# A change to a kernel

A Trainium2 kernel in Tile for eight cores. Each change is traced through the code before it is run; then its result is given, and at the end why.

## The inputs

From the reference program:

~~~python
D_MODEL = 2048
BATCH = 1
SEQ = 256
DEPTH = 1
GRID_W = 64
CTX_LEN = 256
RWKV_HEADS = 16
RWKV_HEAD_DIM = 64
RWKV_WIDTH = RWKV_HEADS * RWKV_HEAD_DIM
DECAY_LORA = 96
ICL_LORA = 96
GATE_LORA = 64
RWKV_GN_EPS = 64e-5
GLA_HEADS = 4
GLA_KEY_DIM = 128
GLA_VAL_DIM = 256
GLA_QK_WIDTH = GLA_HEADS * GLA_KEY_DIM
GLA_V_WIDTH = GLA_HEADS * GLA_VAL_DIM
GLA_GATE_LORA = 16
GLA_TAU = 16.0
GLA_CHUNK = 64
GLA_NORM_EPS = 1e-5
D_FF_RAW = -(-8 * D_MODEL // 3)
D_FF = -(-D_FF_RAW // 256) * 256
NORM_EPS = 1e-6
RWKV_SPLITS = (RWKV_WIDTH, RWKV_WIDTH, RWKV_WIDTH, DECAY_LORA, DECAY_LORA, ICL_LORA, ICL_LORA, GATE_LORA)
GLA_SPLITS = (GLA_QK_WIDTH, GLA_QK_WIDTH, GLA_V_WIDTH, GLA_V_WIDTH, GLA_GATE_LORA, GLA_GATE_LORA)
RWKV_IN = sum(RWKV_SPLITS)
MIX_IN = RWKV_IN + sum(GLA_SPLITS)
N_IN = MIX_IN + 2 * D_MODEL
kernel_name = 'hybrid_rwkv7_gla_gated_dit_block'
~~~

The reference program's inputs, by name, type and shape, before any split over the cores:

~~~text
x: bfloat16 [1, 256, 2048]
c: bfloat16 [1, 2048]
ctx: bfloat16 [1, 256, 2048]
c_ctx: bfloat16 [2048]
ada_w: bfloat16 [1, 2048, 12288]
ada_b: bfloat16 [1, 12288]
norm_pre_mix: bfloat16 [1, 2048]
norm_post_mix: bfloat16 [1, 2048]
norm_pre_ffn: bfloat16 [1, 2048]
norm_post_ffn: bfloat16 [1, 2048]
w_in: bfloat16 [1, 2048, 10720]
shift_mu: bfloat16 [1, 3520]
rwkv_w0: bfloat16 [1, 2, 1024]
rwkv_w2: bfloat16 [1, 2, 96, 1024]
rwkv_a0: bfloat16 [1, 2, 1024]
rwkv_a2: bfloat16 [1, 2, 96, 1024]
rwkv_g2: bfloat16 [1, 64, 1024]
rwkv_k_k: bfloat16 [1, 1024]
rwkv_k_a: bfloat16 [1, 1024]
rwkv_r_k: bfloat16 [1, 16, 64]
rwkv_ln_g: bfloat16 [1, 1024]
rwkv_ln_b: bfloat16 [1, 1024]
w_rwkv_up: bfloat16 [1, 1024, 2048]
gla_alpha_up: bfloat16 [1, 2, 16, 512]
gla_alpha_b: bfloat16 [1, 2, 512]
gla_norm_g: bfloat16 [1, 1024]
w_gla_up: bfloat16 [1, 1024, 2048]
w_out: bfloat16 [1, 2048, 2048]
ffn_w_gate: bfloat16 [1, 2048, 5632]
ffn_w_up: bfloat16 [1, 2048, 5632]
ffn_w_down: bfloat16 [1, 5632, 2048]
~~~

## The kernel

This version passes the check below. Parts that the changes do not touch are left out, as marked.

~~~python
import ml_dtypes
import numpy as np
import concourse.bass as bass
from concourse import mybir
GROUPS = [list(range(8))]
AF = mybir.ActivationFunctionType
OP = mybir.AluOpType
BF = mybir.dt.bfloat16
F32 = mybir.dt.float32
EXP_HALF = float(np.exp(-0.5))
def input_shard_spec():
    e = ("core_a", "core_b", "hbm")
    h = ("core_a", "core_b")
    return {
        "rwkv_w0": (None, None, e), "rwkv_a0": (None, None, e),
        "rwkv_w2": (None, None, None, e), "rwkv_a2": (None, None, None, e),
        "rwkv_g2": (None, None, e),
        "rwkv_k_k": (None, e), "rwkv_k_a": (None, e), "rwkv_ln_g": (None, e), "rwkv_ln_b": (None, e),
        "rwkv_r_k": (None, e, None),
        "w_rwkv_up": (None, None, e), "w_gla_up": (None, None, e), "w_out": (None, e, None),
        "ffn_w_gate": (None, None, e), "ffn_w_up": (None, None, e), "ffn_w_down": (None, e, None),
        "gla_alpha_up": (None, None, None, h), "gla_alpha_b": (None, None, h), "gla_norm_g": (None, e),
# ... lines 23 to 57 left out
def kernel(tc, ins, outs):
    nc = tc.nc
    V, S, T, Q = nc.vector, nc.scalar, nc.tensor, nc.gpsimd
    ds = bass.ds
    ins = {k: v[:] for k, v in ins.items()}
# ... lines 63 to 72 left out
    with tc.sbuf_pool(name="wpool", bufs=1) as wp, tc.sbuf_pool(name="tmp", bufs=1) as tp, \
# ... lines 74 to 78 left out
        def sb(shape, dt, name):
            size = int(np.prod(shape[1:])) * (2 if dt == BF else 4)
            if size <= 256:
                return tp.tile(shape, dt, name=name)
            cls = 512
            while cls < size:
                cls *= 2
            for odd in (544, 1056):
                if odd - 32 < size <= odd:
                    cls = odd
            if size > 512 * 10 and cls - size > 2048:
                cls = size
            q = pool_free.setdefault(cls, [])
            if q:
                tag = q.pop(0)
            else:
                pool_n[cls] = pool_n.get(cls, 0) + 1
                tag = f"c{cls}_{pool_n[cls]}"
            t_ = tp.tile(shape, dt, name=name, tag=tag)
            tile_tag[id(t_)] = (cls, tag, t_)
            return t_
        def free(*tiles):
            for t_ in tiles:
                cls, tag, _ = tile_tag.pop(id(t_))
                pool_free[cls].append(tag)
        def wt(shape, name):
            return wp.tile(shape, BF, name=name, tag="w", bufs=11)
        def acc(name):
            return pp.tile([128, 512], F32, name=name, tag="acc", bufs=2)
        def sm(name, dt=F32, n=512):
            return pp.tile([128, n], dt, name=name, tag="sm", bufs=6)
        alln = [0]
        def anyps(name):
            alln[0] += 1
            return acc(name) if alln[0] % 4 == 0 else sm(name)
        SYNC = mybir.DependencyInfo(mybir.DependencyClass.Sync, mybir.DependencyReason.DATA)
        def gate(ins_, after):
            if after is not None:
                tc.add_manual_dep(ins_.ins, after.ins.name, SYNC, reason="gate")
        load_gate = [None]
        def ld_(out, in_):
            r = nc.sync.dma_start(out=out, in_=in_)
            gate(r, load_gate[0])
            return r
        def mm(out, lhsT, rhs, start=True, stop=True):
            return T.matmul(out, lhsT, rhs, start=start, stop=stop)
        def tt(out, a, b, op, eng=None):
            (eng or V).tensor_tensor(out, a, b, op=op)
        def ts(out, a, s1, s2, o0, o1, eng=None):
            (eng or V).tensor_scalar(out, a, s1, s2, op0=o0, op1=o1)
        def ts1(out, a, s1, o0, eng=None):
            (eng or V).tensor_scalar(out, a, s1, None, op0=o0)
        def stt(out, a, s, b, o0, o1):
            V.scalar_tensor_tensor(out, a, s, b, op0=o0, op1=o1)
        def act(out, a, f, scale=1.0, bias=0.0, **kw):
            S.activation(out, a, f, bias=bias, scale=scale, **kw)
        def bc(ap, n):
            return ap.unsqueeze(2).broadcast_to([ap.shape[0], ap.shape[1], n])
        class Exchanges:
            def __init__(self, dsts, n):
                self.cm = tc.collective(replica_groups=GROUPS, shared_outs=dsts, sems=n)
                self.cc = self.cm.__enter__()
                self.n = 0
            def send(self, dst, src, **kw):
                rs = self.cc.sems[self.n]
                self.n += 1
                inc = self.cc.remote_dma_broadcast_einops(dst, src, remote_sem=rs, **kw)
                self.cc.wait_inc(rs, inc, acquire=[dst])
            def close(self):
                self.cm.__exit__(None, None, None)
# ... lines 149 to 162 left out
        def C(name, rows=slice(0, 128)):
            a, b = coff[name]
            return cst[rows, a:b]
        rows = {}
        nrow = {}
        def prm_rows(tile_, name, n, src, eng=None, cols=slice(0, 128)):
            key = id(tile_)
            a = nrow.get(key, 0)
            nrow[key] = a + n
            rows[name] = (tile_, a)
            if eng == "sp":
                ld_(tile_[a:a + n, cols], src)
            else:
                (eng or nc.gpsimd).dma_start(out=tile_[a:a + n, cols], in_=src)
# ... lines 177 to 192 left out
        L = sb([128, 8, 512], BF, "L")
# ... lines 194 to 232 left out
        def pc(name, j=0, n=1):
            tile_, a = rows[name]
            return (prmA if tile_ is prA else prmB if tile_ is prB else prmC)[:, a + j:a + j + n]
        def ada_cols(ws, name, lo, hi, ps=None):
            n = len(ws)
            for k in range(lo, hi):
                for s_, w in enumerate(ws):
                    for t in range(2):
                        o = (s_ * 2 + t) * 2
                        T.matmul(ps[:, o:o + 2], w[:, k, t * 128:(t + 1) * 128], cT[:, k, :],
                                 start=(k == 0 and o == 0), stop=(k == 15 and o == n * 4 - 2))
# ... lines 244 to 275 left out
        def dcols(n):
            a = dn[0]
            dn[0] += n
            return dcol[:, a:a + n]
# ... lines 280 to 308 left out
        def sq_act(k, a, b, c):
            act(sqj[:, a:b], xt[k // 2][:, k % 2, a:b], AF.Square, accum_out=ssx[:, k, c:c + 1])
        def sq_dve(k, a, b, c):
            xh = xt[k // 2][:, k % 2, a:b]
            V.scalar_tensor_tensor(sqv[:, 0:b - a], xh, 1.0, xh, op0=OP.mult, op1=OP.mult, accum_out=ssx[:, k, c:c + 1])
        def rs_(k):
            ts(rsx[:, k:k + 1], ssx[:, k, 0:1], ssx[:, k, 1:2], 1.0 / 2048, OP.add, OP.mult)
            Q.tensor_scalar(rsx[:, k:k + 1], rsx[:, k:k + 1], 1e-6, None, op0=OP.add)
            tt(rsx[:, k:k + 1], rsx[:, k:k + 1], mhalf[:, 0:1], OP.pow, Q)
        def scale_(k):
            ts1(xt[k // 2][:, k % 2, :], xt[k // 2][:, k % 2, :], rsx[:, k:k + 1], OP.mult)
        hTs = [wt([128, 8, 512], "hTa"), wt([128, 8, 512], "hTb")]
        def hTk(k, a, b):
            return hTs[k // 8][:, k % 8, a:b]
        tps = {}
        def trans(j, kg):
            ps = sm(f"xtp{j}{kg}", BF, 1024)
            for kq in range(4):
                k = 4 * kg + kq
                for t in range(2):
                    T.transpose(ps[:, kq * 256 + t * 128:kq * 256 + (t + 1) * 128], xt[j][:, t, k * 128:(k + 1) * 128], ident)
            tps[j, kg] = ps
        def evac(j, k, eng):
            o, i_ = hTk(k, j * 256, (j + 1) * 256), tps[j, k // 4][:, (k % 4) * 256:(k % 4 + 1) * 256]
            if eng == "V":
                ts(o, i_, s1[:, j, k:k + 1], b1[:, j, k:k + 1], OP.mult, OP.add)
            else:
                act(o, i_, AF.Identity, scale=s1[:, j, k:k + 1], bias=b1[:, j, k:k + 1])
# ... lines 337 to 383 left out
        def proj_k(ps, w, ks, lo=0, n=512):
            for k in ks:
                T.matmul(ps[:, 0:n], w[:, k, :], hTk(k, lo, lo + n), start=(k == 0), stop=(k == 15))
# ... lines 387 to 447 left out
        HP = (slice(0, 64), slice(64, 128))
        def mask(d, j):
            a = coff["masks"][0] + (d * 8 + j) * 64
            return cst[:, a:a + 64]
        def mask_b(d, j, n):
            return mask(d, j).unsqueeze(1).broadcast_to([128, n, 64])
        def c64(ap):
            return ap.rearrange("p (c t) -> p c t", t=64)
        def permuted(ap):
            return ap.rearrange("p (c r) -> p r c", r=4)
        def nat(ap):
            return ap.rearrange("p (r c) -> p r c", r=4)
        def col_rsqrt(ps_ap, n, name, mul, add, maxv=None):
            c_ = sb([128, n], F32, name + "c")
            if maxv is None:
                ts(c_[:], ps_ap, mul, add, OP.mult, OP.add)
            else:
                ts1(c_[:], ps_ap, maxv, OP.max)
            o = sb([128, n], F32, name + "r")
            tt(o[:], c_[:], mhalf[:, 0:n], OP.pow, Q)
            return o
        def shift_a(ps, name, col, segs):
            S.copy(pads[name][:, :, 1:257], ps[:, 0:segs * 256].rearrange("p (s t) -> p s t", t=256))
        def shift_b(cen, name, col, segs):
            pd = pads[name]
            sm_ = sb([128, segs, 256], BF, name + "sum")
            cen = sb([128, segs, 256], BF, name + "cen")
            tt(sm_[:], pd[:, :, 0:256], pd[:, :, 2:258], OP.add)
            ts1(cen[:], pd[:, :, 1:257], omu[:, col:col + 1], OP.mult)
            ts1(sm_[:], sm_[:], hmu[:, col:col + 1], OP.mult)
            out = sb([128, segs * 256], BF, name + "mix")
            tt(out[:].rearrange("p (s t) -> p s t", t=256), sm_[:], cen[:], OP.add)
            free(pd, cen, sm_)
            return out
        def tok64_mm(src, name):
            ps = sm(name + "ps")
            for c in range(8):
                for h in HP:
                    mm(ps[h, c * 64:(c + 1) * 64], src[h, c * 64:(c + 1) * 64], ident[h, h])
            return ps
        def tok64(src, name):
            ps = tok64_mm(src, name)
            o = sb([128, 512], BF, name)
            S.copy(o[:], ps[:])
            return o
        def blockmm(out, lhs, rhs, chunks, start=True, stop=True, oo=0, ro=0):
            for c in chunks:
                for h in HP:
                    mm(out[h, (c - oo) * 64:(c - oo + 1) * 64], lhs[h, c * 64:(c + 1) * 64],
                       rhs[h, (c - ro) * 64:(c - ro + 1) * 64], start=start, stop=stop)
# ... lines 498 to 500 left out
        proj_k(kps, wA[:, 1], range(16))
        kcen = shift_a(kps, "k", 1, 2)
        km = shift_b(kcen, "k", 1, 2)
        ptp4 = sm("ptp4", BF, 1024)
        T.transpose(ptp4[:, 0:64], prC[:], ident[0:64, 0:64])
# ... lines 506 to 508 left out
        act(sqk[:], km[:], AF.Square, scale=pc("k_k"))
        vps = acc("p_v")
        proj_k(vps, wB[:, 0], range(8))
        ps = sm("kss")
        for t in range(4):
            mm(ps[:, 2 * t:2 * t + 2], sqk[:, t * 128:(t + 1) * 128], C("headind"))
        rn = col_rsqrt(ps[:, 0:8], 8, "rn", None, None, 1e-24)
        proj_k(vps, wB[:, 0], range(8, 10))
        free(lo)
        dirs = [dict(), dict()]
        def tw_(d):
            tw = sb([48, 2, 512], BF, f"d{d}tw")
            act(tw[:], L[0:48, 2 * d:2 * d + 2, :], AF.Tanh)
            dirs[d]["tw"] = tw
        def zw(d):
            ps = sm(f"d{d}zw")
            for s_ in range(2):
                mm(ps[:], w2t[:, d, s_, :], dirs[d]["tw"][:, s_, :], start=(s_ == 0), stop=(s_ == 1))
            ld = sb([128, 512], F32, f"d{d}ld")
            act(ld[:], ps[:], AF.Tanh, scale=0.5, bias=hw0[:, d:d + 1])
            dirs[d]["ld"] = ld
            free(dirs[d]["tw"])
        def za(d):
            ps = sm(f"d{d}za")
            for s_ in range(2):
                mm(ps[:], a2t[:, d, s_, :], L[0:48, 4 + 2 * d + s_, :], start=(s_ == 0), stop=(s_ == 1))
            tha = sb([128, 512], BF, f"d{d}tha")
            act(tha[:], ps[:], AF.Tanh, scale=0.5, bias=ha0[:, d:d + 1])
            an = sb([128, 512], BF, f"d{d}an")
            ts(an[:], tha[:], -0.5, -0.5, OP.mult, OP.add, Q)
            dirs[d].update(tha=tha, an=an)
        def be0_(d):
            be0 = sb([128, 512], BF, f"d{d}be0")
            tt(be0[:], kk[:], dirs[d]["an"][:], OP.mult)
            dirs[d]["be0"] = be0
            free(dirs[d]["an"])
        def scan_(d):
            ld = dirs[d]["ld"]
            ts(ld[:], ld[:], -0.5 * EXP_HALF, -0.5 * EXP_HALF, OP.mult, OP.add)
            b = sb([128, 512], F32, f"d{d}b")
            if d == 0:
                V.tensor_tensor_scan(b[:], reset[:], ld[:], 0.0, op0=OP.mult, op1=OP.add)
            else:
                V.tensor_tensor_scan(b[:, ::-1], reset[:], ld[:, ::-1], 0.0, op0=OP.mult, op1=OP.add)
            dirs[d]["b"] = b
        def exps(d):
            D = dirs[d]
            lo_, hi_ = (1, 65) if d == 0 else (0, 64)
            Ep, b = Eps[d], D["b"]
            act(Ep[:, :, lo_:hi_], c64(b[:]), AF.Exp)
            Em = sb([128, 512], BF, f"d{d}Em")
            act(Em[:], b[:], AF.Exp, scale=-1.0)
            Wc = sb([128, 8], F32, f"d{d}Wc")
            act(Wc[:], c64(b[:])[:, :, 63 if d == 0 else 0], AF.Exp)
            free(D["ld"], b)
            D.update(Em=Em, Wc=Wc, Wprev=Ep[:, :, 0:64] if d == 0 else Ep[:, :, 1:65], Win=Ep[:, 4:8, lo_:hi_])
        def kd_(d):
            D = dirs[d]
            fk = sb([128, 512], BF, f"d{d}fk")
            ts(fk[:], D["tha"][:], hka, oka, OP.mult, OP.add)
            kd = sb([128, 512], BF, f"d{d}kd")
            tt(kd[:], km[:], fk[:], OP.mult)
            D.update(kd=kd)
            free(D["tha"], fk)
        def albe(d):
            D = dirs[d]
            al = sb([128, 512], BF, f"d{d}al")
            tt(c64(al[:]), c64(kk[:]), D["Wprev"], OP.mult)
            be = sb([128, 512], BF, f"d{d}be")
            tt(be[:], D["be0"][:], D["Em"][:], OP.mult)
            D.update(al=al, be=be)
            free(D["be0"])
        def ka_(d):
            D = dirs[d]
            ka = sb([128, 512], BF, f"d{d}ka")
            tt(ka[:], D["kd"][:], D["Em"][:], OP.mult)
            D.update(ka=ka)
            free(D["Em"])
        def rho_(d):
            D = dirs[d]
            rho = sb([128, 256], BF, f"d{d}rho")
            tt(c64(rho[:]), c64(rm[:]), D["Win"], OP.mult)
            D.update(rho=rho)
            free(Eps[d])
        def NT_mm(d):
            D = dirs[d]
            D["NTp"] = sm(f"e{d}NT")
            blockmm(D["NTp"], D["be"], D["al"], A8)
        def NT_ev(d):
            D = dirs[d]
            NT = sb([128, 512], BF, f"e{d}NTs")
            tt(c64(NT[:]), c64(D["NTp"][:]), mask_b(d, 0, 8), OP.mult)
            tt(c64(NT[:]), c64(NT[:]), C("ident2").unsqueeze(1).broadcast_to([128, 8, 64]), OP.add)
            TbT = sb([128, 512], BF, f"e{d}TbT0")
            tt(c64(TbT[:]), c64(NT[:]), mask_b(d, 2, 8), OP.mult)
            D.update(NT=NT, TbT=TbT)
        def Tb0(d):
            D = dirs[d]
            D["Tb"] = tok64(D["TbT"], f"e{d}Tb")
        def LK_(d):
            D = dirs[d]
            ps = sm(f"e{d}LK")
            blockmm(ps, D["ka"], D["al"], A8)
            LK = sb([128, 512], BF, f"e{d}LKs")
            tt(c64(LK[:]), c64(ps[:]), mask_b(d, 0, 8), OP.mult)
            D["LK"] = LK
        def M_(d):
            D = dirs[d]
            ps = sm(f"e{d}M")
            blockmm(ps, D["ka"], D["rho"], X4, oo=4, ro=4)
            for c in X4:
                for h in HP:
                    mm(ps[h, 256 + (c - 4) * 64:256 + (c - 3) * 64], D["be"][h, c * 64:(c + 1) * 64], D["rho"][h, (c - 4) * 64:(c - 3) * 64])
            M = sb([128, 512], BF, f"e{d}Ms")
            tt(c64(M[:]), c64(ps[:]), mask_b(d, 1, 8), OP.mult)
            D["M"] = M
        def tk(d, a, b):
            D = dirs[d]
            if a == "al":
                D["AZ"] = sb([128, 8, 2, 64], BF, f"e{d}AZ")
                ps = tok64_mm(D[a], f"e{d}{b}")
                S.copy(D["AZ"][:, :, 0, :], c64(ps[:]))
            else:
                D[b] = tok64(D[a], f"e{d}{b}")
            if a != "be":
                free(D[a])
        def Z_(d):
            D = dirs[d]
            ps = sm(f"e{d}Z")
            blockmm(ps, D["LK"], vtok, A8)
            S.copy(D["AZ"][:, :, 1, :], c64(ps[:]))
            free(D["LK"])
        def lev_W(d, l):
            D = dirs[d]
            ps = sm(f"i{d}{l}W")
            blockmm(ps, D["NT"], D["Tb"], A8)
            W = sb([128, 512], BF, f"i{d}{l}Ws")
            tt(c64(W[:]), c64(ps[:]), mask_b(d, 3 + l, 8), OP.mult)
            D["W"] = W
        def lev_T(d, l):
            D = dirs[d]
            W, Tb, TbT = D["W"], D["Tb"], D["TbT"]
            if l < 4:
                ps = sm(f"i{d}{l}T")
                blockmm(ps, TbT, W, A8)
                nb = sb([128, 512], BF, f"i{d}{l}nb")
                S.copy(nb[:], ps[:])
            ps = sm(f"i{d}{l}TT")
            blockmm(ps, W, TbT, A8)
            nT = sb([128, 512], BF, f"i{d}{l}nT")
            S.copy(nT[:], ps[:])
            free(W, TbT)
            if l < 4:
                free(Tb)
                D["Tb"] = nb
            D["TbT"] = nT
        def f_AU(d, hf):
            D = dirs[d]
            if hf == 0:
                D["AU"] = sb([128, 8, 2, 64], BF, f"f{d}AU")
            ps = sm(f"f{d}AU{hf}")
            for c in range(4 * hf, 4 * hf + 4):
                o = (c - 4 * hf) * 128
                for h in HP:
                    mm(ps[h, o:o + 128], D["TbT"][h, c * 64:(c + 1) * 64], D["AZ"][h, c].rearrange("p a b -> p (a b)"))
            (S.copy if hf == 0 else V.tensor_copy)(D["AU"][:, 4 * hf:4 * hf + 4].rearrange("p a b c -> p (a b c)"), ps[:])
        identrow = sb([128, 512], BF, "identrow")
        Q.tensor_copy(c64(identrow[:]), C("ident2").unsqueeze(1).broadcast_to([128, 8, 64]))
        def f_P(d):
            D = dirs[d]
            ps = sm(f"f{d}PT")
            mm(ps[:], ident, identrow[:], True, False)
            for c in A8:
                for h in HP:
                    mm(ps[h, c * 64:(c + 1) * 64], D["AU"][h, c, 0], D["bt"][h, c * 64:(c + 1) * 64], False, c == 7)
            PT = sb([128, 512], BF, f"f{d}PTs")
            S.copy(PT[:], ps[:])
            D["PT"] = PT
        def f_R(d):
            D = dirs[d]
            ps = sm(f"f{d}Rh")
            mm(ps[:, 0:256], ident, D["rho"][:], True, False)
            for c in X4:
                x_ = c - 4
                for h in HP:
                    mm(ps[h, x_ * 64:(x_ + 1) * 64], D["AU"][h, c, 0], D["M"][h, 256 + x_ * 64:256 + (x_ + 1) * 64], False, c == 7)
            Rh = sb([128, 256], BF, f"f{d}Rhs")
            V.tensor_copy(Rh[:], ps[:, 0:256])
            D["Rh"] = Rh
        G = dict()
        gdir = [dict(), dict()]
        def g_z(d):
            ps = sm(f"gz{d}")
            for s_ in range(4):
                mm(ps[:], gl_t[96:100, 4 * d + s_, :], L[96:100, 4 * d + s_, :], start=(s_ == 0), stop=(s_ == 3))
            gdir[d]["z"] = ps
        def g_sp():
            for d in range(2):
                ps = gdir[d]["z"]
                sp = sb([128, 512], F32, f"gsp{d}")
                act(sp[:, 0:256], ps[:, 0:256], AF.Softplus, scale=-1.0, bias=nab[:, d:d + 1])
                act(permuted(sp[:, 256:512]), nat(ps[:, 256:512]), AF.Softplus, scale=-1.0, bias=nab[:, d:d + 1])
                gdir[d]["sp"] = sp
        def g_scan(d):
            sp = gdir[d]["sp"]
            cx = sb([128, 257], F32, f"g{d}cx")
            cb = sb([128, 256], F32, f"g{d}cb")
            if d == 0:
                Q.memset(cx[:, 256:257], 0.0)
                V.tensor_tensor_scan(cx[:, 0:256][:, ::-1], onesb[:], sp[:, 0:256][:, ::-1], 0.0, op0=OP.mult, op1=OP.add)
                V.tensor_tensor_scan(cb[:], reset[:, 0:256], sp[:, 256:512], 0.0, op0=OP.mult, op1=OP.add)
            else:
                Q.memset(cx[:, 0:1], 0.0)
                V.tensor_tensor_scan(cx[:, 1:257], onesb[:], sp[:, 0:256], 0.0, op0=OP.mult, op1=OP.add)
                V.tensor_tensor_scan(cb[:, ::-1], reset[:, 0:256], sp[:, 256:512][:, ::-1], 0.0, op0=OP.mult, op1=OP.add)
            gdir[d].update(cx=cx, cb=cb)
        def g_rb(d):
            cb = gdir[d]["cb"]
            mid = 31 if d == 0 else 32
            rb = sb([128, 256], F32, f"g{d}rb")
            tt(c64(rb[:]), c64(cb[:]), c64(cb[:])[:, :, mid:mid + 1].broadcast_to([128, 4, 64]), OP.subtract, Q)
            gdir[d]["rb"] = rb
        def g_exp(d):
            E_ = gdir[d]
            cx, cb, rb = E_["cx"], E_["cb"], E_["rb"]
            mid, end = (31, 63) if d == 0 else (32, 0)
            cxe = cx[:, 1:257] if d == 0 else cx[:, 0:256]
            exx = sb([128, 256], BF, f"g{d}ex")
            act(exx[:], cxe, AF.Exp, scale=-1.0 / 16)
            eq = sb([128, 256], BF, f"g{d}eq")
            ek = sb([128, 256], BF, f"g{d}ek")
            act(eq[:], rb[:], AF.Exp, scale=-1.0 / 16)
            act(ek[:], rb[:], AF.Exp, scale=1.0 / 16)
            m_ = c64(cb[:])[:, :, mid]
            e_ = c64(rb[:])[:, :, end]
            fac = sb([128, 4], F32, f"g{d}fac")
            f0 = sb([128, 4], F32, f"g{d}f0")
            act(f0[:], m_, AF.Exp, scale=-1.0 / 16)
            Q.memset(fac[:], 0.0)
            if d == 0:
                tt(fac[:, 0:3], e_[:, 0:3], m_[:, 1:4], OP.add, Q)
            else:
                tt(fac[:, 1:4], e_[:, 1:4], m_[:, 0:3], OP.add, Q)
            act(fac[:], fac[:], AF.Exp, scale=-1.0 / 16)
            E_.update(exx=exx, eq=eq, ek=ek, fac=fac, f0=f0)
            free(E_["sp"], cx, cb, rb)
        def g_kx(d):
            E_ = gdir[d]
            kx = sb([128, 512], BF, f"g{d}kx")
            tt(kx[:, 0:256], G["gk"][:, 0:256], E_["exx"][:], OP.mult, Q)
            tt(kx[:, 256:512], G["gk"][:, 256:512], E_["ek"][:], OP.mult, Q)
            E_["kx"] = kx
            free(E_["exx"], E_["ek"])
        def g_qx(d):
            E_ = gdir[d]
            qx = sb([128, 256], BF, f"g{d}qx")
            tt(qx[:], G["gq"][:], E_["eq"][:], OP.mult, Q)
            E_["qx"] = qx
            free(E_["eq"])
        def g_kt(d):
            E_ = gdir[d]
            ps = sm(f"g{d}kt")
            for t in range(4):
                mm(ps[:, t * 128:(t + 1) * 128], E_["kx"][:, t * 128:(t + 1) * 128], ident)
            kt = sb([128, 4, 128], BF, f"g{d}kts")
            S.copy(kt[:], ps[:].rearrange("p (t v) -> p t v", v=128))
            E_["kt"] = kt
        def g_k(a, b):
            if a == 0:
                G["psk"] = acc("p_gk")
            proj_k(G["psk"], wC[:, 0], range(a, b))
            if b == 16:
                gk = sb([128, 512], BF, "gk")
                S.copy(gk[:, 0:256], G["psk"][:, 0:256])
                S.copy(permuted(gk[:, 256:512]), nat(G["psk"][:, 256:512]))
                G["gk"] = gk
        def g_v(a, b):
            if a == 0:
                G["psv"] = acc("p_gv")
            proj_k(G["psv"], wC[:, 1], range(a, b))
            if b == 16:
                gvm = sb([128, 512], BF, "gvm")
                S.copy(gvm[:, 0:256], G["psv"][:, 0:256])
                S.copy(permuted(gvm[:, 256:512]), nat(G["psv"][:, 256:512]))
                G["gvm"] = gvm
        def g_vt():
            ps = sm("gvt")
            for t in range(4):
                mm(ps[:, t * 128:(t + 1) * 128], G["gvm"][:, t * 128:(t + 1) * 128], ident)
            gvt = sb([128, 4, 128], BF, "gvt_s")
            S.copy(gvt[:], ps[:].rearrange("p (t v) -> p t v", v=128))
            gve = G["gve"]
            for e in range(2):
                Q.tensor_copy(gve[e][HP[e]], gvt[HP[e], 2:4, :])
            G.update(gvt=gvt)
            free(G["gvm"])
        def g_q(a, b):
            if a == 0:
                G["psq"] = acc("p_gq")
            proj_k(G["psq"], wD[:, 0], range(a, b), 256, 256)
            if b == 16:
                gq = sb([128, 256], BF, "gq")
                act(permuted(gq[:]), nat(G["psq"][:, 0:256]), AF.Copy, scale=float(128 ** -0.5))
                G["gq"] = gq
        def g_g(a, b):
            if a == 0:
                G["psg"] = acc("p_gg")
            proj_k(G["psg"], wD[:, 1], range(a, b), 256, 256)
            if b == 16:
                gth = sb([128, 256], F32, "gth")
                act(permuted(gth[:]), nat(G["psg"][:, 0:256]), AF.Tanh, scale=0.5)
                gsil = sb([128, 256], F32, "gsil")
                stt(permuted(gsil[:]), permuted(gth[:]), 1.0, nat(G["psg"][:, 0:256]), OP.add, OP.mult)
                free(gth)
                G["gsil"] = gsil
        def g_att():
            ps = sm("gatt")
            for d in range(2):
                for c in range(4):
                    o = (d * 2 + c // 2) * 64
                    mm(ps[HP[c % 2], o:o + 64], gdir[d]["kx"][:, 256 + c * 64:256 + (c + 1) * 64], gdir[d]["qx"][:, c * 64:(c + 1) * 64])
            att = G["att"]
            for d in range(2):
                for e in range(2):
                    tt(att[HP[e], d, :, e, :], ps[HP[e], d * 128:(d + 1) * 128].rearrange("p (a t) -> p a t", t=64),
                       mask(d, 1)[HP[e]].unsqueeze(1).broadcast_to([64, 2, 64]), OP.mult)
        def g_zero():
            G["att"] = sb([128, 2, 2, 2, 64], BF, "att")
            Q.memset(G["att"][:], 0.0)
            G["gve"] = [sb([128, 2, 128], BF, "gve0"), sb([128, 2, 128], BF, "gve1")]
            for e in range(2):
                Q.memset(G["gve"][e][HP[1 - e]], 0.0)
        cords = [[0, 1, 2, 3], [3, 2, 1, 0]]
        def g_S(d, i):
            D = gdir[d]
            cord = cords[d]
            ps = sm(f"gS{d}{i}")
            s_ = sb([128, 128], BF, f"gs{d}_{i}")
            if i == 0:
                for t in range(2):
                    mm(ps[:, 0:128], D["kt"][:, t, :], G["gvt"][:, t, :], t == 0, t == 1)
                ts1(s_[:], ps[:, 0:128], D["f0"][:, cord[0]:cord[0] + 1], OP.mult)
            else:
                c = cord[i - 1]
                mm(ps[:, 0:128], D["kt"][:, 2 + c // 2, :], G["gve"][c % 2][:, c // 2, :], True, False)
                mm(ps[:, 0:128], ident, D[f"s{c}"][:], False, True)
                ts1(s_[:], ps[:, 0:128], D["fac"][:, c:c + 1], OP.mult)
            D[f"s{cord[i]}"] = s_
        def g_o():
            ops = sm("o_gla")
            for pr in range(2):
                o = ops[:, pr * 128:(pr + 1) * 128]
                for d in range(2):
                    mm(o, G["gvt"][:, 2 + pr, :], G["att"][:, d, pr].rearrange("p a b -> p (a b)"), d == 0, False)
                for e in range(2):
                    c = 2 * pr + e
                    for d in range(2):
                        mm(ops[:, c * 64:(c + 1) * 64], gdir[d][f"s{c}"][:], gdir[d]["qx"][:, c * 64:(c + 1) * 64], False, d == 1 and e == 1)
            gsq = sb([128, 256], BF, "gsq")
            act(gsq[:], ops[:, 0:256], AF.Square)
            og = sb([128, 256], F32, "og")
            stt(og[:], ops[:, 0:256], pc("ng"), G["gsil"][:], OP.mult, OP.mult)
            G.update(gsq=gsq, og=og)
        def g_ss():
            ps = sm("gss")
            for t in range(2):
                mm(ps[:, t:t + 1], G["gsq"][:, t * 128:(t + 1) * 128], onesb[:, 0:1])
            gss = sb([128, 2], F32, "gss_s")
            V.tensor_copy(gss[:], ps[:, 0:2])
            exB.send(gsa[:], gss[:], repeat="R p a -> S p R a")
        def g_rs():
            gsm = sb([128, 2, 8], F32, "gsm")
            tt(gsm[:], gsa[:].rearrange("p r a -> p a r"), pmask[:].unsqueeze(1).broadcast_to([128, 2, 8]), OP.mult)
            gst = sb([128, 2], F32, "gst")
            V.reduce_sum(gst[:], gsm[:], axis=mybir.AxisListType.X)
            G["grs"] = col_rsqrt(gst[:], 2, "grs", 1.0 / 256, 1e-5)
        yb_op = [None]
        def g_y():
            grb = sb([128, 2, 128], BF, "grb")
            ts1(grb[:], bc(G["grs"][:], 128), 0.5, OP.mult)
            ps = sm("grbp")
            for t in range(2):
                mm(ps[:, t * 128:(t + 1) * 128], grb[:, t, :], ident)
            yb = sb([128, 256], BF, "yb")
            yb_op[0] = V.tensor_tensor(nat(yb[:]), permuted(G["og"][:]), permuted(ps[:, 0:256]), op=OP.mult)
            exB.send(YB[:], yb[:], repeat="R p f -> S p R f")
        gth2 = [sb([128, 2, 256], BF, f"gate{j}") for j in range(2)]
        gps = {}
        def gate_mm(j, a, b):
            if a == 0:
                gps[j] = acc(f"p_gate{j}")
            for i in range(a, b):
                t, k = i // 16, i % 16
                T.matmul(gps[j][:, t * 256:(t + 1) * 256], wG[j][:, k, t * 128:(t + 1) * 128], hTk(k, 256, 512), start=(k == 0), stop=(k == 15))
            if b == 32:
                act(gth2[j][:], gps[j][:].rearrange("p (t f) -> p t f", t=2), AF.Tanh, scale=0.5)
        m2 = sb([128, 8, 8], F32, "m2")
        gsa = sb([128, 8, 2], F32, "gsa")
        YB = sb([128, 8, 256], BF, "YB")
        YA = sb([128, 8, 256], BF, "YA")
        fill = []
        def F(n=1):
            for _ in range(n):
                if fill:
                    fill.pop(0)()
        tw_(0)
        za(0)
        zw(0)
        tw_(1)
        proj_k(vps, wB[:, 0], range(10, 13))
        rnb = sb([128, 8, 64], BF, "rnb")
        V.tensor_copy(rnb[:], bc(rn[:], 64))
        ps = sm("knb")
        for t in range(4):
            mm(ps[:, t * 128:(t + 1) * 128], rnb[:, 2 * t:2 * t + 2, :].rearrange("p a b -> p (a b)"), ident)
        scan_(0)
        kk = sb([128, 512], BF, "kk")
        stt(kk[:], km[:], pc("k_k"), ps[:], OP.mult, OP.mult)
        free(sqk, rnb)
        za(1)
        proj_k(vps, wB[:, 0], range(13, 16))
        zw(1)
        rps = acc("p_r")
        proj_k(rps, wB[:, 1], range(16), 256, 256)
        be0_(0)
        exps(0)
        albe(0)
        NT_mm(0)
        fill += [lambda i=i: g_k(i, i + 1) for i in range(16)]
        fill += [lambda i=i: g_q(i, i + 2) for i in range(0, 16, 2)]
        fill += [lambda i=i: g_v(i, i + 1) for i in range(16)]
        fill += [lambda i=i: g_g(i, i + 2) for i in range(0, 16, 2)]
        scan_(1)
        shift_a(vps, "v", 2, 2)
        F(2)
        exps(1)
        NT_ev(0)
        Tb0(0)
        F(1)
        shift_a(rps, "r", 0, 1)
        be0_(1)
        lev_W(0, 0)
        albe(1)
        F(1)
        NT_mm(1)
        lev_T(0, 0)
        kd_(0)
        NT_ev(1)
        F(1)
        lev_W(0, 1)
        Tb0(1)
        ka_(0)
        F(1)
        lev_T(0, 1)
        lev_W(1, 0)
        F(1)
        vm = shift_b(None, "v", 2, 2)
        lev_W(0, 2)
        lev_T(1, 0)
        F(1)
        tk(0, "al", "at")
        lev_W(1, 1)
        lev_T(0, 2)
        F(1)
        vtok = tok64(vm, "vtok")
        lev_W(0, 3)
        F(1)
        kd_(1)
        lev_T(1, 1)
        LK_(0)
        F(1)
        ka_(1)
        lev_W(1, 2)
        lev_T(0, 3)
        F(2)
        Z_(0)
        lev_W(0, 4)
        rm = shift_b(None, "r", 0, 1)
        F(1)
        lev_T(1, 2)
        rho_(0)
        F(2)
        g_z(0)
        g_z(1)
        g_sp()
        tk(1, "al", "at")
        lev_W(1, 3)
        lev_T(0, 4)
        F(2)
        LK_(1)
        rho_(1)
        g_scan(0)
        lev_T(1, 3)
        F(2)
        tk(0, "be", "bt")
        g_scan(1)
        g_rb(0)
        g_rb(1)
        Z_(1)
        f_AU(0, 0)
        lev_W(1, 4)
        F(2)
        M_(0)
        f_AU(0, 1)
        exB = Exchanges([m2[:], gsa[:], YB[:], YA[:]], 4)
        g_zero()
        lev_T(1, 4)
        F(3)
        f_P(0)
        M_(1)
        tk(1, "be", "bt")
        f_R(0)
        F(2)
        f_AU(1, 0)
        f_AU(1, 1)
        g_exp(0)
        tk(0, "ka", "kt")
        F(2)
        f_P(1)
        tk(1, "ka", "kt")
        f_R(1)
        F(100)
        g_exp(1)
        g_kx(0)
        g_qx(0)
        g_kx(1)
        g_qx(1)
        ps = sm("g2ps")
        for s_ in range(8):
            mm(ps[:, 0:256], gl_t[64:72, s_, :], L[64:72, s_, 256:512], start=(s_ == 0), stop=(s_ == 7))
        gout = sb([128, 256], BF, "gout")
        S.copy(gout[:], ps[:, 0:256])
        free(L)
        fill += [lambda: g_vt(), lambda: g_kt(0), lambda: g_kt(1), g_att]
        for i in range(4):
            fill += [lambda i=i: g_S(0, i), lambda i=i: g_S(1, i)]
        fill += [lambda i=i: gate_mm(0, i, i + 4) for i in range(0, 32, 4)]
        for D in dirs:
            free(D["AZ"], D["NT"], D["Tb"], D["TbT"], D["be"], D["rho"])
        free(identrow)
        order = [[0, 1, 2, 3, 4, 5, 6, 7], [3, 2, 1, 0, 7, 6, 5, 4]]
        St = [None, None]
        st_ps = [sm("stf"), sm("stb")]
        for i in range(8):
            for d in range(2):
                D = dirs[d]
                c = order[d][i]
                cs = slice(c * 64, (c + 1) * 64)
                D[f"S{i}"] = St[d]
                if i < 7:
                    ps = st_ps[d]
                    for h in HP:
                        mm(ps[h, cs], D["kt"][h, cs], vtok[h, cs], True, False)
                        mm(ps[h, cs], D["bt"][h, cs], D["AU"][h, c, 1], False, i == 0)
                    if i > 0:
                        for h in HP:
                            mm(ps[h, cs], D["PT"][h, cs], St[d][h, :], False, True)
                    nS = sb([128, 64], BF, f"S{d}{i}")
                    ts1(nS[:], ps[:, cs], D["Wc"][:, c:c + 1], OP.mult)
                    St[d] = nS
                F(1)
        yps = sm("yps")
        for x_ in range(4):
            c = x_ + 4
            cs = slice(c * 64, (c + 1) * 64)
            xs = slice(x_ * 64, (x_ + 1) * 64)
            for d in range(2):
                D = dirs[d]
                i = order[d].index(c)
                for h in HP:
                    mm(yps[h, xs], vtok[h, cs], D["M"][h, xs], d == 0, False)
                    mm(yps[h, xs], D["AU"][h, c, 1], D["M"][h, 256 + x_ * 64:256 + (x_ + 1) * 64], False, False)
                    mm(yps[h, xs], D[f"S{i}"][h, :], D["Rh"][h, xs], False, d == 1)
        ysb = sb([128, 256], BF, "ysb")
        V.tensor_copy(ysb[:], yps[:, 0:256])
        ksum = sb([128, 256], BF, "ksum2")
        tt(ksum[:], dirs[0]["kd"][:, 256:512], dirs[1]["kd"][:, 256:512], OP.add)
        F(1)
        ps = sm("ycp")
        mm(ps[:, 0:256], C("center"), ysb[:])
        ysq = sb([128, 256], BF, "ysq")
        act(ysq[:], ps[:, 0:256], AF.Square)
        g_o()
        rk = sb([128, 256], BF, "rk")
        stt(rk[:], rm[:], pc("r_k"), ksum[:], OP.mult, OP.mult)
        ps2 = sm("bon")
        ps3 = sm("yvar")
        for t in range(2):
            mm(ps3[:, 2 * t:2 * t + 2], ysq[:, t * 128:(t + 1) * 128], C("headmean"))
        yr = col_rsqrt(ps3[:, 0:4], 4, "yr", 1.0, 64e-5)
        mm(ps2[:, 0:256], C("headones"), rk[:])
        g_ss()
        yc = sb([128, 256], F32, "yc")
        ts1(yc[:], ps[:, 0:256], pc("ln_g"), OP.mult)
        bonus = sb([128, 256], BF, "bonus")
        tt(bonus[:], ps2[:, 0:256], vm[:, 256:512], OP.mult)
        ts1(bonus[:], bonus[:], pc("ln_b"), OP.add)
        F(2)
        yrb = sb([128, 4, 64], BF, "yrb")
        V.tensor_copy(yrb[:], bc(yr[:], 64))
        ps = sm("yrbp")
        for t in range(2):
            mm(ps[:, t * 128:(t + 1) * 128], yrb[:, 2 * t:2 * t + 2, :].rearrange("p a b -> p (a b)"), ident)
        F(1)
        tt(yc[:], yc[:], ps[:, 0:256], OP.mult)
        tt(yc[:], yc[:], bonus[:], OP.add)
        ya = sb([128, 256], BF, "ya")
        tt(ya[:], yc[:], gout[:], OP.mult)
        g_rs()
        exB.send(YA[:], ya[:], repeat="R p f -> S p R f")
        F(100)
        g_y()
        a2ps = sm("adaps2")
        gate_mm(1, 0, 32)
        ada_cols(ada2, "2", 0, 16, a2ps)
        mod2 = sb([128, 8], F32, "mod2")
        tt(mod2[:], a2ps[:, 0:16].rearrange("p (a b) -> p a b", b=2)[:, :, 0], pc("adab", 4, 8), OP.add)
        load_gate[0] = yb_op[0]
        exB.send(m2[:], mod2[:], repeat="R p a -> S p R a")
        exB.close()
        for D in gdir:
            free(D["kx"], D["qx"], D["kt"])
        free(ysb, ysq, yc, yrb, bonus, gout, ksum, rk, rm, vm, km, kk, vtok)
        free(*[G[n] for n in ("gk", "gq", "gvt", "att", "og", "gsq", "gsil")])
        for D in dirs:
            free(D["M"], D["AU"], D["PT"], D["Rh"], D["bt"], D["kt"], D["kd"])
        gv = ins["ffn_w_gate"][0].rearrange("(k p) n -> p k n", p=128)
        uv = ins["ffn_w_up"][0].rearrange("(k p) n -> p k n", p=128)
        wF = [[None] * 4, [None] * 4]
        def load_F(hf, q):
            w = wt([128, 4, 2, 352], f"wF{hf}{q}")
            ld_(w[:, :, 0, :], gv[:, 4 * q:4 * q + 4, hf * 352:hf * 352 + 352])
            ld_(w[:, :, 1, :], uv[:, 4 * q:4 * q + 4, hf * 352:hf * 352 + 352])
            wF[hf][q] = w
        wN = []
        dv = ins["ffn_w_down"][0]
        KD = [(0, 128), (128, 128), (256, 96), (352, 128), (480, 128), (608, 96)]
        def load_N(j):
            w = wt([128, 2, 2048], f"wN{j}")
            for i in range(2):
                a, n = KD[2 * j + i]
                ld_(w[0:n, i], dv[a:a + n])
            wN.append(w)
        for q in range(4):
            load_F(0, q)
        mT = sb([128, 2, 256], BF, "mT")
        mb = sb([128, 2, 256], F32, "mb")
        ma = sb([128, 2, 256], F32, "ma")
        for j, Y in ((0, YA), (1, YB)):
            ps = acc(f"p_up{j}")
            for t in range(2):
                for k in range(8):
                    T.matmul(ps[:, t * 256:(t + 1) * 256], wU[:, j, k, t * 128:(t + 1) * 128], Y[:, k, :], start=(k == 0), stop=(k == 7))
            pv = ps[:].rearrange("p (a b) -> p a b", b=256)
            if j == 0:
                stt(mb[:], gth2[j][:], 1.0, pv, OP.add, OP.mult)
            else:
                for t in range(2):
                    tk_ = slice(t * 128, t * 128 + 128)
                    stt(ma[:, :, tk_], gth2[j][:, :, tk_], 1.0, pv[:, :, tk_], OP.add, OP.mult)
                    tt(mT[:, :, tk_], ma[:, :, tk_], mb[:, :, tk_], OP.add)
        free(ma, mb, YA, YB, *gth2)
        def sec2(j):
            return m2[:, :, 2 * j:2 * j + 2]
        def k16(ap):
            return ap.rearrange("p (r t) -> p r t", t=2)
        gxc = sb([128, 128], BF, "gxc")
        sh2 = sb([128, 16], F32, "sh2")
        s2 = sb([128, 16], F32, "s2")
        GX = [sb([128, 512], F32, "GX0"), sb([128, 512], F32, "GX1")]
        def mod_cols():
            tt(k16(gxc[:, 0:16]), sec2(0), k16(pc("npost", 0, 16)), OP.mult)
            tt(k16(gxc[:, 16:32]), sec2(3), k16(pc("npostF", 0, 16)), OP.mult)
            V.tensor_copy(k16(sh2[:]), sec2(1))
            ts1(k16(s2[:]), sec2(2), 1.0, OP.add)
            tt(s2[:], s2[:], pc("npreF", 0, 16), OP.mult)
            ptg = sm("gxt", BF, 1024)
            for j in range(2):
                T.transpose(ptg[0:16, 128 * j:128 * j + 128], gxc[:, 16 * j:16 * j + 16], ident)
            gr = sb([16, 256], BF, "gxr")
            V.tensor_copy(gr[:], ptg[0:16, 0:256])
            for j in range(2):
                ps = sm(f"gxb{j}")
                for c in range(4):
                    mm(ps[:, c * 128:(c + 1) * 128], csl[:, c * 128:(c + 1) * 128], gr[:, 128 * j:128 * j + 128])
                if j == 0:
                    V.tensor_copy(GX[j][:], ps[:])
                else:
                    S.copy(GX[j][:], ps[:])
        zlast = [None]
        def token_reduce(name, kt, lhs, rhs, scale, ex, rcv, mid=None):
            part = sb([128, 2, 2, 1024], BF, "part")
            zp = sm(name + "z")
            for half in range(2):
                for t in range(2):
                    for g in range(2):
                        ps = acc(f"{name}{half}{t}{g}") if g == 0 else sm(f"{name}{half}{t}{g}")
                        for k in range(kt):
                            T.matmul(ps[:], lhs(k, t), rhs(k, half * 2 + g), start=(k == 0), stop=(k == kt - 1))
                        if g == 0:
                            act(part[:, half, t, 0:512], ps[:], AF.Copy, scale=scale)
                        else:
                            ts1(part[:, half, t, 512:1024], ps[:], scale, OP.mult)
                ex.send(rcv[:, half], part[:, half], rearrange="R (S q) t f -> S (R q) t f")
            if mid is not None:
                mid()
            for half in range(2):
                for g in range(2):
                    fg = half * 2 + g
                    for t in range(2):
                        zlast[0] = T.matmul(zp[32 * fg:32 * fg + 32, :], C("sel")[:, t * 32:(t + 1) * 32], rcv[:, half, t, g * 512:(g + 1) * 512],
                                 start=(t == 0), stop=(t == 1))
            free(part, rcv)
            return zp
        def row_rstd(src, name, junk):
            ssq = sb([128, 1], F32, name + "ss")
            act(junk, src, AF.Square, accum_out=ssq[:])
            ps = sm(name + "sp")
            mm(ps[:, 0:1], gind[:], ssq[:])
            return col_rsqrt(ps[:, 0:1], 1, name, 1.0 / 2048, 1e-6)
        junk = sb([128, 512], BF, "junk")
        rcv = sb([128, 2, 2, 1024], BF, "rcv")
        H2 = sb([128, 8, 16, 32], BF, "H2")
        ex = Exchanges([rcv[:], H2[:]], 3)
        z = token_reduce("wo", 2, lambda k, t: mT[:, k, t * 128:(t + 1) * 128], lambda k, g: wO[:, k, g * 512:(g + 1) * 512], 0.5, ex, rcv, mod_cols)
        load_gate[0] = zlast[0]
        for q in range(3):
            load_F(1, q)
        rz = row_rstd(z[:], "rz", junk[:])
        x2 = sb([128, 512], F32, "x2")
        stt(x2[:], z[:], rz[:], GX[0][:], OP.mult, OP.mult)
        tt(x2[:], x2[:], xres[:], OP.add)
        r2 = row_rstd(x2[:], "r2", junk[:])
        hn = sb([128, 512], BF, "hn")
        ts1(hn[:], x2[:], r2[:], OP.mult)
        ps = sm("hnt", BF, 1024)
        for c in range(4):
            T.transpose(ps[:, c * 128:(c + 1) * 128], hn[:, c * 128:(c + 1) * 128], ident)
        h2f = sb([128, 16, 32], F32, "h2f")
        h2 = sb([128, 16, 32], BF, "h2")
        pv = ps[:, 0:512].rearrange("p (c g i) -> p g c i", c=4, g=4)
        tt(h2f[:].rearrange("p (g c) i -> p g c i", c=4), pv,
           s2[:].rearrange("p (g c) -> p g c", c=4).unsqueeze(3).broadcast_to([128, 4, 4, 32]), OP.mult)
        load_gate[0] = V.tensor_tensor(h2[:], h2f[:], bc(sh2[:], 32), op=OP.add)
        ex.send(H2[:], h2[:], repeat="R p k i -> S p R k i")
        ex.close()
        rcv2 = sb([128, 2, 2, 1024], BF, "rcv2")
        XO = sb([128, 8, 512], BF, "XO")
        ex = Exchanges([rcv2[:], XO[:]], 3)
        free(h2f, h2, hn)
        load_F(1, 3)
        for j in range(3):
            load_N(j)
        load_gate[0] = None
        def rhs2(k):
            return H2[:, :, k, :].rearrange("p r (t q) -> p t r q", t=2)
        actT = sb([128, 6, 256], BF, "actT")
        for j in range(6):
            ps = anyps(f"ff{j}")
            n = KD[j][1]
            a = (j % 3) * 128
            for gu in range(2):
                for k in range(16):
                    T.matmul(ps[0:n, gu * 256:(gu + 1) * 256], wF[j // 3][k // 4][:, k % 4, gu, a:a + n], rhs2(k), start=(k == 0), stop=(k == 15))
            fth = sb([128, 256], F32, f"fth{j}")
            act(fth[0:n], ps[0:n, 0:256], AF.Tanh, scale=0.5)
            stt(fth[0:n], fth[0:n], 1.0, ps[0:n, 0:256], OP.add, OP.mult)
            stt(actT[0:n, j, :], fth[0:n], 0.5, ps[0:n, 256:512], OP.mult, OP.mult)
            free(fth)
        free(H2)
        def dl(k, t):
            return actT[0:KD[k][1], k, t * 128:(t + 1) * 128]
        def dr(k, g):
            return wN[k // 2][0:KD[k][1], k % 2, g * 512:(g + 1) * 512]
        z = token_reduce("dn", 6, dl, dr, 1.0, ex, rcv2)
        rz = row_rstd(z[:], "rf", junk[:])
        x3 = sb([128, 512], F32, "x3")
        stt(x3[:], z[:], rz[:], GX[1][:], OP.mult, OP.mult)
        xo = sb([128, 512], BF, "xo")
        tt(xo[:], x3[:], x2[:], OP.add)
        ex.send(XO[:], xo[:], repeat="R p f -> S p R f")
        ex.close()
        ov = outs[0][0].rearrange("(t r q) (g f) -> g t q r f", t=2, r=8, g=4)
        for g in range(4):
            for t in range(2):
                eng = nc.sync if t == 0 else nc.scalar
                eng.dma_start(out=ov[g, t], in_=XO[32 * g + 16 * t:32 * g + 16 * t + 16])
        ms.__exit__(None, None, None)
~~~

## The check

Each version is built for the chip and then run in the instruction-level simulator with its race detector on. The run must end, and the outputs must be finite and agree with the reference within bounds. A version can fail by a data race, a semaphore race, a deadlock, NaN or inf, wrong values, a read of memory that it has not written, or a refusal by the build. The simulator fills memory that was never written with NaN and refuses most reads of bytes that still belong to an earlier tile. Tile gives a tile its slot at its first write; tiles of one tag take their slots in the order in which the code first writes them, while other ready work may be reordered; a deadlock over slots is found when the kernel is built.

## Change 1, to the kernel above

~~~diff
--- before.py
+++ after.py
@@ -925,123 +925,99 @@
         kk = sb([128, 512], BF, "kk")
         stt(kk[:], km[:], pc("k_k"), ps[:], OP.mult, OP.mult)
         free(sqk, rnb)
+        zw(1)
+        exps(0)
         za(1)
         proj_k(vps, wB[:, 0], range(13, 16))
-        zw(1)
+        scan_(1)
         rps = acc("p_r")
         proj_k(rps, wB[:, 1], range(16), 256, 256)
         be0_(0)
-        exps(0)
         albe(0)
         NT_mm(0)
+        exps(1)
+        shift_a(vps, "v", 2, 2)
         fill += [lambda i=i: g_k(i, i + 1) for i in range(16)]
         fill += [lambda i=i: g_q(i, i + 2) for i in range(0, 16, 2)]
-        fill += [lambda i=i: g_v(i, i + 1) for i in range(16)]
-        fill += [lambda i=i: g_g(i, i + 2) for i in range(0, 16, 2)]
-        scan_(1)
-        shift_a(vps, "v", 2, 2)
-        F(2)
-        exps(1)
+        F(3)
         NT_ev(0)
         Tb0(0)
         F(1)
-        shift_a(rps, "r", 0, 1)
         be0_(1)
+        albe(1)
         lev_W(0, 0)
-        albe(1)
         F(1)
         NT_mm(1)
         lev_T(0, 0)
-        kd_(0)
         NT_ev(1)
         F(1)
+        Tb0(1)
         lev_W(0, 1)
-        Tb0(1)
-        ka_(0)
-        F(1)
+        shift_a(rps, "r", 0, 1)
+        kd_(0)
         lev_T(0, 1)
         lev_W(1, 0)
-        F(1)
-        vm = shift_b(None, "v", 2, 2)
+        ka_(0)
         lev_W(0, 2)
         lev_T(1, 0)
         F(1)
+        lev_W(1, 1)
+        vm = shift_b(None, "v", 2, 2)
+        lev_T(0, 2)
         tk(0, "al", "at")
-        lev_W(1, 1)
-        lev_T(0, 2)
-        F(1)
-        vtok = tok64(vm, "vtok")
         lev_W(0, 3)
-        F(1)
-        kd_(1)
         lev_T(1, 1)
         LK_(0)
+        lev_W(1, 2)
+        vtok = tok64(vm, "vtok")
+        kd_(1)
+        lev_T(0, 3)
         F(1)
+        lev_W(0, 4)
         ka_(1)
-        lev_W(1, 2)
-        lev_T(0, 3)
-        F(2)
+        lev_T(1, 2)
         Z_(0)
-        lev_W(0, 4)
+        lev_W(1, 3)
         rm = shift_b(None, "r", 0, 1)
-        F(1)
-        lev_T(1, 2)
+        tk(1, "al", "at")
+        lev_T(0, 4)
+        LK_(1)
         rho_(0)
-        F(2)
-        g_z(0)
-        g_z(1)
-        g_sp()
-        tk(1, "al", "at")
-        lev_W(1, 3)
-        lev_T(0, 4)
-        F(2)
-        LK_(1)
+        lev_T(1, 3)
+        tk(0, "be", "bt")
+        lev_W(1, 4)
+        M_(0)
+        f_AU(0, 0)
+        f_AU(0, 1)
+        Z_(1)
         rho_(1)
-        g_scan(0)
-        lev_T(1, 3)
-        F(2)
-        tk(0, "be", "bt")
-        g_scan(1)
-        g_rb(0)
-        g_rb(1)
-        Z_(1)
-        f_AU(0, 0)
-        lev_W(1, 4)
-        F(2)
-        M_(0)
-        f_AU(0, 1)
+        lev_T(1, 4)
+        tk(0, "ka", "kt")
+        f_P(0)
+        M_(1)
+        f_R(0)
+        f_AU(1, 0)
+        f_AU(1, 1)
+        tk(1, "be", "bt")
         exB = Exchanges([m2[:], gsa[:], YB[:], YA[:]], 4)
         g_zero()
-        lev_T(1, 4)
-        F(3)
-        f_P(0)
-        M_(1)
-        tk(1, "be", "bt")
-        f_R(0)
-        F(2)
-        f_AU(1, 0)
-        f_AU(1, 1)
-        g_exp(0)
-        tk(0, "ka", "kt")
-        F(2)
+        g_z(0)
         f_P(1)
+        g_z(1)
         tk(1, "ka", "kt")
         f_R(1)
-        F(100)
-        g_exp(1)
-        g_kx(0)
-        g_qx(0)
-        g_kx(1)
-        g_qx(1)
+        g_sp()
+        F(20)
         ps = sm("g2ps")
         for s_ in range(8):
             mm(ps[:, 0:256], gl_t[64:72, s_, :], L[64:72, s_, 256:512], start=(s_ == 0), stop=(s_ == 7))
         gout = sb([128, 256], BF, "gout")
         S.copy(gout[:], ps[:, 0:256])
         free(L)
-        fill += [lambda: g_vt(), lambda: g_kt(0), lambda: g_kt(1), g_att]
-        for i in range(4):
-            fill += [lambda i=i: g_S(0, i), lambda i=i: g_S(1, i)]
+        fill += [lambda: (g_v(0, 2), g_scan(0)), lambda: (g_v(2, 4), g_scan(1)), lambda: (g_v(4, 6), g_rb(0)), lambda: (g_v(6, 8), g_rb(1)),
+                 lambda: (g_v(8, 10), g_exp(0)), lambda: (g_v(10, 12), g_kx(0), g_qx(0)), lambda: (g_v(12, 14), g_exp(1)), lambda: (g_v(14, 16), g_kx(1), g_qx(1)),
+                 lambda: g_vt(), lambda: g_g(0, 4), lambda: g_kt(0), lambda: g_g(4, 8), lambda: g_kt(1), lambda: g_S(0, 0), lambda: g_S(1, 0), lambda: g_att()]
+        fill += [lambda: g_S(0, 1), lambda: g_S(1, 1), lambda: (g_S(0, 2), g_S(1, 2)), lambda: (g_S(0, 3), g_S(1, 3)), lambda: g_g(8, 16)]
         fill += [lambda i=i: gate_mm(0, i, i + 4) for i in range(0, 32, 4)]
         for D in dirs:
             free(D["AZ"], D["NT"], D["Tb"], D["TbT"], D["be"], D["rho"])
@@ -1083,12 +1059,11 @@
         V.tensor_copy(ysb[:], yps[:, 0:256])
         ksum = sb([128, 256], BF, "ksum2")
         tt(ksum[:], dirs[0]["kd"][:, 256:512], dirs[1]["kd"][:, 256:512], OP.add)
-        F(1)
+        F(2)
         ps = sm("ycp")
         mm(ps[:, 0:256], C("center"), ysb[:])
         ysq = sb([128, 256], BF, "ysq")
         act(ysq[:], ps[:, 0:256], AF.Square)
-        g_o()
         rk = sb([128, 256], BF, "rk")
         stt(rk[:], rm[:], pc("r_k"), ksum[:], OP.mult, OP.mult)
         ps2 = sm("bon")
@@ -1096,20 +1071,23 @@
         for t in range(2):
             mm(ps3[:, 2 * t:2 * t + 2], ysq[:, t * 128:(t + 1) * 128], C("headmean"))
         yr = col_rsqrt(ps3[:, 0:4], 4, "yr", 1.0, 64e-5)
+        F(1)
         mm(ps2[:, 0:256], C("headones"), rk[:])
-        g_ss()
+        F(1)
         yc = sb([128, 256], F32, "yc")
         ts1(yc[:], ps[:, 0:256], pc("ln_g"), OP.mult)
         bonus = sb([128, 256], BF, "bonus")
         tt(bonus[:], ps2[:, 0:256], vm[:, 256:512], OP.mult)
         ts1(bonus[:], bonus[:], pc("ln_b"), OP.add)
-        F(2)
+        F(1)
+        g_o()
         yrb = sb([128, 4, 64], BF, "yrb")
         V.tensor_copy(yrb[:], bc(yr[:], 64))
         ps = sm("yrbp")
         for t in range(2):
             mm(ps[:, t * 128:(t + 1) * 128], yrb[:, 2 * t:2 * t + 2, :].rearrange("p a b -> p (a b)"), ident)
-        F(1)
+        g_ss()
+        F(2)
         tt(yc[:], yc[:], ps[:, 0:256], OP.mult)
         tt(yc[:], yc[:], bonus[:], OP.add)
         ya = sb([128, 256], BF, "ya")
~~~

### Trace

1. The hunks, in order.
 - Hunk 1a (head): `zw(1)` and `exps(0)` move ahead of `za(1)`. `scan_(1)`, `exps(1)` and `shift_a(vps…)` move ahead of the `fill +=` lines. This touches the 2048-byte tags (ld, b), the 1024-byte tags (Em, tha, an) and the `acc` slots.
 - Hunk 1b: `fill` loses `g_v` and `g_g`. The level steps, `tk`, `LK_`, `Z_`, `M_`, `f_*` and the `rps` shift are reordered, using `sm` slots and 1024-byte tags.
 - Hunk 1c: `Exchanges`, `g_zero`, `g_z` and `g_sp` move later. `g_scan`, `g_rb`, `g_exp`, `g_kx` and `g_qx` leave the straight line, and `F(100)` becomes `F(20)`.
 - Hunk 1d: new `fill` entries pair `g_v` pieces with the GLA vector work; `g_g` and `g_S` follow.
 - Hunk 2: `F(1)` becomes `F(2)`, and `g_o()` is removed from its old place.
 - Hunk 3: extra `F(1)` calls; `g_o()` and `g_ss()` move later.

2. Head producers. `zw(1)` needs `dirs[1]["tw"]`, set by the earlier `tw_(1)`. `exps(0)` needs `b` from `scan_(0)`, which stands above the kk block. `scan_(1)` needs `ld` from `zw(1)`, and `exps(1)` follows `scan_(1)`. `be0_(0)` reads `kk` and `an` of d=0, from `za(0)`; `be0_(1)` reads `an` from `za(1)`. `albe(1)` reads `Wprev` and `Em` from `exps(1)`. Every name exists before its first read.

3. The `acc` tag has two slots. Is `psk` first written while both are held? In the printed order `vps` comes before `rps`, and `psk` is first written in `F(3)`. `shift_a(vps, "v", 2, 2)` stands just above that, so `vps` is released by an instruction earlier in the code, while `rps` holds the other slot until `shift_a(rps…)`. The next tile is `psq`, at the 17th fill item.
 - Pops before `F(20)` are 3+1+1+1+1+1 = 8, so `psq` starts inside `F(20)`, after `shift_a(rps…)`.
 - The item before it, `g_k(15, 16)`, evacuates `psk`.
 - `psv` starts after `psq` is read. `psg` starts after `g_v(14, 16)` copies `psv`. `p_gate0` starts after `g_g(8, 16)` has read `psg`.
 No wait points forward in the code.

4. Fill counts. The first list has 16+8 = 24 entries. Eight are gone before `F(20)`, which takes the other 16 and then finds an empty list, so `gk` and `gq` are complete. The new list has 4+4+8 = 16 entries, then 5, then 8 gate entries. `F(1)` sits inside `for d`, so the state loop pops 8×2 = 16, ending with `g_att`. `F(2)` then takes `g_S(0, 1)` and `g_S(1, 1)`. The three `F(1)` calls take the i=2 pair, the i=3 pair and `g_g(8, 16)`. `g_o()` stands directly after the third, so `s0..s3` in both directions and `gsil` exist. The later `F(2)` takes two gate entries and `F(100)` the remaining six.

5. Order inside the new entries. `g_scan(0)` reads `sp` from `g_sp()`, issued before `F(20)`. Then come scan 1, rb 0, rb 1, exp 0, kx/qx 0, exp 1 and kx/qx 1. Each `g_exp(d)` comes after its scan and rb, and each `g_kx(d)` after its exp and after `gk`. `g_v(14, 16)` has b == 16 and makes `gvm`; `g_vt` then reads and frees it, after `g_zero` created `gve`. `g_g(0, 4)` has a == 0 and `g_g(8, 16)` has b == 16. `g_kt(0)` and `g_kt(1)` precede `g_S(0, 0)` and `g_S(1, 0)`. The lambdas call the helpers with their arguments, and those that return tuples do no harm.

6. If a later tile takes that tag before `LK_(0)`, its first write would wait for a slot that the old tile holds until `LK_(0)` has read it: a wait that points forward in the code and can deadlock. The 1024-byte FIFO must be traced. Lines 506 to 508 and earlier are left out, so the trace starts with an empty free list at `tw_(0)`; any surplus only puts more tags ahead of `al`.
 - `free(sqk, rnb)` gives 2, if `sqk` is of this class (its shape is not printed); counting it out only makes one more fresh tag. Em0 and tha1 take them; an1 and be0 are fresh. an0 goes to al0, and be0's tag goes to Em1.
 - NT, TbT, Tb and be0_1 are fresh; an1 goes to al1; W takes be0_1. `lev_T(0, 0)` frees 3, and NT1, TbT1 and Tb1 take them.
 - `kd_(0)` leaves 2 and `lev_T(0, 1)` takes 2 and frees 3. `lev_W(1, 0)` leaves 2, `ka_(0)` 2, `lev_W(0, 2)` 1. `lev_T(1, 0)` leaves 3 and `lev_W(1, 1)` 2.
 - `shift_b` for v takes both plus one fresh tag and frees 2. `lev_T(0, 2)` takes 2 and frees 3.

7. At that point `tk(0, "al", "at")` appends al0 behind three tags; its `AZ` is 2048 bytes, another class. `lev_W(0, 3)` takes one and `lev_T(1, 1)` takes two, which leaves al0 at the head. `LK_(0)` then issues its matmuls before `LK = sb(...)`. Only that tile takes al0's tag, and its first write reads the `ps` those matmuls filled. The margin is exactly zero tags, but it holds.

8. The same for d=1. After LK takes al0's tag the list holds 3. `lev_W(1, 2)` leaves 2 and `vtok` 1. `kd_(1)` takes the last and a fresh one and frees 2. `lev_T(0, 3)` leaves 3, `lev_W(0, 4)` 2, `ka_(1)` 2, `lev_T(1, 2)` 3. `Z_(0)` frees LK, giving 4, and `lev_W(1, 3)` leaves 3. al1 joins with three ahead. `lev_T(0, 4)` takes only nT, so two tags still stand ahead when `LK_(1)` reads `al`.

9. The other early frees. `tk(d, "ka", "kt")` frees ka, whose readers `LK_` and `M_` stand earlier for both directions. `rho_(d)` frees `Eps[d]` after `albe(d)`. `f_R(1)` and `f_P(1)` precede the bulk frees of rho, AZ and identrow. `free(L)` follows `g_z` and the `g2ps` matmuls. `Z_(0)` follows `vtok` and the `AZ` from `tk`; `Z_(1)` precedes `f_AU(1, 0)`; `M_(0)` and `M_(1)` follow `rho_(0)` and `rho_(1)`. `f_AU(1, …)` follows `lev_T(1, 4)`, and both `f_P` calls follow their `tk(d, "be", "bt")`.

10. The six `sm` slots. z0 and z1 live across `f_P(1)`, `tk(1, "ka", "kt")` and `f_R(1)`: at most five tiles, each evacuated by an instruction needing nothing later. In the loop `stf` and `stb` hold two; the fill tiles share four and drain at once. In the tail, `ycp` and `bon` are held across four g_S tiles, two per `F(1)`; each is drained by its own `ts1` right behind it. Accumulation groups stay in their own banks, and the Trainium skill's PSUM page says a `first_mm` clears bits of its own bank only, so spreading `psg` over the loop does not disturb its sum.

11. Space. The 2048-byte class needs AZ, AU and sp, two each; the old order overlapped the same six. cb, rb, gvm and kx now appear after nine 1024-byte tags return. cx (1028 bytes) uses the 1056 class, where the pads and `Eps` tags are free. No growth is visible.

12. Exchanges. `exB` still has four sends in the order gsa, YA, YB, m2. `g_ss()` still precedes `g_rs()`, and with the sends in the same order each wait keeps its semaphore. No operand changes engine or memory; GpSimd still reads only SBUF.

13. Weighing. The riskiest access is `LK_(0)` reading freed `al`, closed by its allocating LK only after the matmuls with exactly three tags consumed. No fault was found; the remaining doubt lies in the left-out weight loads. The forecast is a pass.

Verdict before the run: it passes the check (chance of passing: 88 in 100).

### Result

The version passed the check.

## Why change 1 passed

A near version deadlocked:

~~~text
concourse.bass_interp.DeadlockException: Deadlock detected!
Tile p_gk_748 (needed by I-749, InstMatmult from kernel.py::386) is waiting for a slot of tag 'acc' of pool 'psum' (bufs=2); all of that tag's slots are held by p_r_703, p_v_621.
Tile wO_588 (needed by I-589, InstDMACopy from kernel.py::120) is waiting for a slot of tag 'w' of pool 'wpool' (bufs=11); all of that tag's slots are held by ada2_558, ada3_560, ada4_562, ada5_564, hTa_297, hTb_298, wC_552, wD_553, wG0_566, wG1_568, wU_585.
If the tiles on a line above must be live at the same time, raise bufs= for their tag or give some of them another tag.
[cut]
~~~

From that version to this one:

~~~diff
--- before.py
+++ after.py
@@ -937,4 +937,5 @@
         NT_mm(0)
         exps(1)
+        shift_a(vps, "v", 2, 2)
         fill += [lambda i=i: g_k(i, i + 1) for i in range(16)]
         fill += [lambda i=i: g_q(i, i + 2) for i in range(0, 16, 2)]
@@ -946,5 +947,4 @@
         albe(1)
         lev_W(0, 0)
-        shift_a(vps, "v", 2, 2)
         F(1)
         NT_mm(1)
~~~

The tightest place is the `acc` tag, which `acc` declares with `bufs=2`. `p_v` and `p_r` have taken both slots before the first fill item runs `G["psk"] = acc("p_gk")`. The version holds because `shift_a(vps, "v", 2, 2)` stands above `F(3)`. Its `S.copy(pads[name]…, ps[:, 0:segs * 256]…)` is the last reader of `vps`, so `p_v` gives up its slot before `p_gk` is first written. `p_r` may then stay until its own `shift_a`, because no `acc` tile after `p_gk` starts before that line.

The near version had the same `shift_a(vps…)` after `lev_W(0, 0)`, below `F(3)`. Its message names exactly this: `p_gk_748` waits for tag `acc`, "held by p_r_703, p_v_621". The rule, stated under the check, is that a tile takes its slot at its first write and tiles of a tag do so in code order. Likely the copy stood behind work queued after the `p_gk` matmul; the message is cut before such a chain. The `wO_588` line is likely a follow-on: the weight tiles it waits on have readers after the stalled matmul.

On a chip. No chip run of this version is shown, and a pass in the simulator leaves that open.

The trace in hindsight. The forecast was right, and step 3 decided it: it names the two slots, the holders and the moved `shift_a`. Recounted, 3+1+1+1+1+1 = 8 pops before `F(20)` and 16 left are correct, as are the 16 loop pops in step 4.

Step 10 is false in saying that `bon` is held across four g_S tiles. A tile takes its slot at its first write, and `mm(ps2[:, 0:256], …)` stands after the first `F(1)`, so `bon` is held across the two tiles of the second call only; `ycp` alone is held across all four. Step 10 is also false in saying that `z1` lives across `f_P(1)`: `g_z(1)` stands after that call, so only `z0` does. Its count of at most five tiles stands.

Steps 6 and 8 rest on left-out lines: the starting free list and the class of `sqk` are not printed. The closing of `al` needs the three tags ahead of it but not those two facts: a surplus only puts more tags ahead, and `sqk` outside the class only makes one more fresh tag. Step 11 gives no total. The pass settles the doubt about space and weight loads for the build.

To carry over. When accumulation tiles of a two-slot tag are moved or their evacuation is reordered, check that the last reader of one holder stands in the code before the first write of the third tile.
